# PLE stage rewritten as a three-deep software pipeline with its first input tile loaded early, and start-up weight loading staged around the first activations

A Trainium2 kernel in raw Bass for eight cores, reviewed for correctness before it was run.

## The reference

~~~python
import jax, jax.numpy as jnp
from jax import lax
import numpy as np
D_MODEL = 1024
BATCH = 8
SEQ = 4096
DEPTH = 2
N_MIXERS = 2
D_FF = 2816
D_PLE = 256
CONV_WIDTH = 3
RET_HEADS = 4
RET_QK_DIM = D_MODEL // RET_HEADS
RET_V_DIM = 2 * RET_QK_DIM
RET_CHUNK = 128
ROPE_BASE = 10000.0
NORM_EPS = 1e-6
N_CONV_LAYERS = (DEPTH + N_MIXERS - 1) // N_MIXERS
N_RET_LAYERS = DEPTH // N_MIXERS
N_NORMS = 8
FFN1_PRE, FFN1_POST, MIX_PRE, MIX_POST, FFN2_PRE, FFN2_POST, PLE_PRE, PLE_POST = range(N_NORMS)
kernel_name = "hybrid_shortconv_retention_macaron"
def rmsnorm(x, g):
    xf = x.astype(jnp.float32)
    y = xf * lax.rsqrt(jnp.mean(xf * xf, axis=-1, keepdims=True) + NORM_EPS)
    return (y * g.astype(jnp.float32)).astype(x.dtype)
def swiglu(x, w_gate, w_up, w_down):
    return (jax.nn.silu(x @ w_gate) * (x @ w_up)) @ w_down
def short_conv_mixer(x, w_in, conv_w, w_out):
    T = x.shape[1]
    b, c, h = jnp.split(x @ w_in, 3, axis=-1)
    u = c * h
    u_pad = jnp.pad(u, ((0, 0), (CONV_WIDTH - 1, 0), (0, 0)))
    v = conv_w[0] * u_pad[:, 0:T]
    for k in range(1, CONV_WIDTH):
        v = v + conv_w[k] * u_pad[:, k:k + T]
    return (b * v) @ w_out
def rotary(x, pos):
    half = x.shape[-1] // 2
    inv_freq = 1.0 / (ROPE_BASE ** jnp.linspace(0.0, 1.0, half, dtype=jnp.float32))
    ang = pos.astype(jnp.float32)[:, None] * inv_freq[None, :]
    cos = jnp.cos(ang)[:, None, :]
    sin = jnp.sin(ang)[:, None, :]
    x1, x2 = x[..., :half], x[..., half:]
    return jnp.concatenate([x1 * cos - x2 * sin, x2 * cos + x1 * sin], axis=-1)
def retention_mixer(x, w_in, w_out):
    Bsz, T, _ = x.shape
    H, dk, dv, C = RET_HEADS, RET_QK_DIM, RET_V_DIM, RET_CHUNK
    n_chunks = T // C
    f32 = jnp.float32
    proj = x @ w_in
    q, k, v, g = jnp.split(proj, [H * dk, 2 * H * dk, 2 * H * dk + H * dv], axis=-1)
    pos = jnp.arange(T)
    q = rotary(q.reshape(Bsz, T, H, dk).astype(f32), pos)
    k = rotary(k.reshape(Bsz, T, H, dk).astype(f32), pos) * (dk ** -0.5)
    v = v.reshape(Bsz, T, H, dv).astype(f32)
    log_gamma = jnp.log1p(-jnp.exp2(-5.0 - jnp.arange(H, dtype=f32)))
    idx = jnp.arange(C, dtype=f32)
    diff = idx[:, None] - idx[None, :]
    intra_decay = jnp.where(diff >= 0.0,
                            jnp.exp(log_gamma[:, None, None] * jnp.maximum(diff, 0.0)[None]),
                            0.0)
    q_decay = jnp.exp(log_gamma[:, None] * (idx + 1.0))[None, :, :, None]
    k_decay = jnp.exp(log_gamma[:, None] * (C - 1.0 - idx))[None, :, :, None]
    chunk_decay = jnp.exp(log_gamma * C)[None, :, None, None]
    def to_chunks(a):
        return a.reshape(Bsz, n_chunks, C, H, a.shape[-1]).transpose(1, 0, 3, 2, 4)
    def step(state, qkv):
        qc, kc, vc = qkv
        scores = jnp.einsum('bhid,bhjd->bhij', qc, kc) * intra_decay
        inner = jnp.einsum('bhij,bhje->bhie', scores, vc)
        cross = jnp.einsum('bhid,bhde->bhie', qc * q_decay, state)
        new_state = chunk_decay * state + jnp.einsum('bhjd,bhje->bhde', kc * k_decay, vc)
        return new_state, inner + cross
    state0 = jnp.zeros((Bsz, H, dk, dv), f32)
    _, out = lax.scan(step, state0, (to_chunks(q), to_chunks(k), to_chunks(v)))
    out = out.transpose(1, 0, 3, 2, 4).reshape(Bsz, T, H, dv)
    out = out * lax.rsqrt(jnp.mean(out * out, axis=-1, keepdims=True) + NORM_EPS)
    y = jax.nn.silu(g) * out.reshape(Bsz, T, H * dv).astype(x.dtype)
    return y @ w_out
def setup_inputs(seed: int = 0) -> dict:
    key = jax.random.key(seed)
    ks = jax.random.split(key, 16)
    f32 = jnp.float32
    def w(k, shape, fan_in):
        return jax.random.normal(k, shape, f32) * (fan_in ** -0.5)
    ret_in_width = 2 * RET_HEADS * RET_QK_DIM + 2 * RET_HEADS * RET_V_DIM
    return {
        "x": jax.random.normal(ks[0], (BATCH, SEQ, D_MODEL), f32),
        "p": jax.random.normal(ks[1], (DEPTH, BATCH, SEQ, D_PLE), f32),
        "norm_g": 1.0 + 0.05 * jax.random.normal(ks[2], (DEPTH, N_NORMS, D_MODEL), f32),
        "ffn1_w_gate": w(ks[3], (DEPTH, D_MODEL, D_FF), D_MODEL),
        "ffn1_w_up": w(ks[4], (DEPTH, D_MODEL, D_FF), D_MODEL),
        "ffn1_w_down": w(ks[5], (DEPTH, D_FF, D_MODEL), D_FF),
        "ffn2_w_gate": w(ks[6], (DEPTH, D_MODEL, D_FF), D_MODEL),
        "ffn2_w_up": w(ks[7], (DEPTH, D_MODEL, D_FF), D_MODEL),
        "ffn2_w_down": w(ks[8], (DEPTH, D_FF, D_MODEL), D_FF),
        "conv_w_in": w(ks[9], (N_CONV_LAYERS, D_MODEL, 3 * D_MODEL), D_MODEL),
        "conv_w": w(ks[10], (N_CONV_LAYERS, CONV_WIDTH, D_MODEL), CONV_WIDTH),
        "conv_w_out": w(ks[11], (N_CONV_LAYERS, D_MODEL, D_MODEL), D_MODEL),
        "ret_w_in": w(ks[12], (N_RET_LAYERS, D_MODEL, ret_in_width), D_MODEL),
        "ret_w_out": w(ks[13], (N_RET_LAYERS, RET_HEADS * RET_V_DIM, D_MODEL), RET_HEADS * RET_V_DIM),
        "ple_w_proj": w(ks[14], (DEPTH, D_PLE, D_MODEL), D_PLE),
        "ple_w_gate": w(ks[15], (DEPTH, D_MODEL, D_MODEL), D_MODEL),
    }
def reference(x, p, norm_g, ffn1_w_gate, ffn1_w_up, ffn1_w_down, ffn2_w_gate, ffn2_w_up, ffn2_w_down,
              conv_w_in, conv_w, conv_w_out, ret_w_in, ret_w_out, ple_w_proj, ple_w_gate):
    for i in range(DEPTH):
        g = norm_g[i]
        h = swiglu(rmsnorm(x, g[FFN1_PRE]), ffn1_w_gate[i], ffn1_w_up[i], ffn1_w_down[i])
        x = x + 0.5 * rmsnorm(h, g[FFN1_POST])
        xn = rmsnorm(x, g[MIX_PRE])
        j = i // N_MIXERS
        if i % N_MIXERS == 0:
            h = short_conv_mixer(xn, conv_w_in[j], conv_w[j], conv_w_out[j])
        else:
            h = retention_mixer(xn, ret_w_in[j], ret_w_out[j])
        x = x + rmsnorm(h, g[MIX_POST])
        h = swiglu(rmsnorm(x, g[FFN2_PRE]), ffn2_w_gate[i], ffn2_w_up[i], ffn2_w_down[i])
        x = x + 0.5 * rmsnorm(h, g[FFN2_POST])
        gate = jax.nn.sigmoid(rmsnorm(x, g[PLE_PRE]) @ ple_w_gate[i])
        e = (p[i].astype(x.dtype) @ ple_w_proj[i]) * gate
        x = x + rmsnorm(e, g[PLE_POST])
    return x
~~~

## The kernel before

This version passed the check below.

~~~python
import numpy as np
import concourse.bass as bass
import concourse.mybir as mybir
from concourse.bass_utils import run_bass_kernel_spmd
F32 = mybir.dt.float32
BF16 = mybir.dt.bfloat16
AF = mybir.ActivationFunctionType
ALU = mybir.AluOpType
P = 128
D = 1024
KC = D // P
DFF = 2816
FC = DFF // P
DPLE = 256
TT = 512
NB = TT // P
EPS = 1e-6
H = 4
DK = 256
DV = 512
CH = 128
N_CORES = 8
SEQ = 4096
BLK = 128
UNIT = 1024
SLOT = 2 * UNIT
FFN1_PRE, FFN1_POST, MIX_PRE, MIX_POST, FFN2_PRE, FFN2_POST, PLE_PRE, PLE_POST = range(8)
class View:
    __slots__ = ("ap", "blocks")
    def __init__(self, ap, blocks):
        self.ap = ap
        self.blocks = blocks
class Buf:
    def __init__(self, ap, space, off, shape, esz):
        self.ap, self.space, self.off, self.shape, self.esz = ap, space, off, tuple(shape), esz
        st, acc = [], 1
        for n in reversed(self.shape):
            st.append(acc)
            acc *= n
        self.strides = tuple(reversed(st))
        self.nbytes = acc * esz
        self.cache = {}
    def __getitem__(self, idx):
        if not isinstance(idx, tuple):
            idx = (idx,)
        key = tuple((i.start, i.stop) if isinstance(i, slice) else i for i in idx)
        got = self.cache.get(key)
        if got is not None:
            return got
        idx = idx + (slice(None),) * (len(self.shape) - len(idx))
        rng = []
        for i, n in zip(idx, self.shape):
            if isinstance(i, int):
                rng.append((i, i + 1))
            else:
                a, b, s = i.indices(n)
                assert s == 1
                rng.append((a, b))
        L = 1
        d = len(rng) - 1
        while d >= 0:
            a, b = rng[d]
            if a == 0 and b == self.shape[d]:
                L *= self.shape[d]
                d -= 1
                continue
            break
        starts = [0]
        if d >= 0:
            a, b = rng[d]
            L *= (b - a)
            starts = [a * self.strides[d]]
            for dd in range(d - 1, -1, -1):
                a, b = rng[dd]
                starts = [s0 + i * self.strides[dd] for i in range(a, b) for s0 in starts]
        blk = 2048 if self.space == "ps" else BLK
        blocks = set()
        for s0 in starts:
            lo = (self.off + s0 * self.esz) // blk
            hi = (self.off + (s0 + L) * self.esz - 1) // blk
            for b in range(lo, hi + 1):
                blocks.add((self.space, b))
        v = View(self.ap[(slice(None),) + idx], blocks)
        self.cache[key] = v
        return v
    def all(self):
        return self[tuple(slice(None) for _ in self.shape)]
class Op:
    __slots__ = ("eng", "fn", "deps", "sig", "sem", "val", "inc", "is_dma")
    def __init__(self, eng, fn, is_dma):
        self.eng, self.fn, self.is_dma = eng, fn, is_dma
        self.deps = set()
        self.sig = is_dma
        self.sem = None
        self.val = 0
        self.inc = 16 if is_dma else 1
class Prog:
    ENGS = ("pe", "act", "dve", "pool", "sp")
    NDMA_SEM = 12
    NSEM = {"pool": 8}
    def __init__(self):
        self.ops = {e: [] for e in self.ENGS}
        self.state = {}
        self.dma_count = {e: 0 for e in self.ENGS}
        self.dma_last = {}
    def add(self, eng, fn, reads=(), writes=(), dma=False):
        op = Op(eng, fn, dma)
        deps = op.deps
        st = self.state
        for v in reads:
            for b in v.blocks:
                e = st.get(b)
                if b[0] == "ps":
                    if e is not None:
                        if e[0] is not None and not (e[0].eng == eng and e[2]):
                            deps.add(e[0])
                    continue
                if e is not None and e[0] is not None:
                    deps.add(e[0])
        for v in writes:
            for b in v.blocks:
                e = st.get(b)
                if e is not None:
                    if e[0] is not None:
                        deps.add(e[0])
                    deps.update(e[1])
        for v in reads:
            for b in v.blocks:
                e = st.get(b)
                if b[0] == "ps":
                    st[b] = [op, [], True]
                elif e is None:
                    st[b] = [None, [op]]
                else:
                    e[1].append(op)
        for v in writes:
            for b in v.blocks:
                if b[0] == "ps":
                    st[b] = [op, [], False]
                else:
                    st[b] = [op, []]
        deps.discard(op)
        if dma:
            n = self.dma_count[eng]
            self.dma_count[eng] = n + 1
            nsem = self.NSEM.get(eng, self.NDMA_SEM)
            slot = n % nsem
            prev = self.dma_last.get((eng, slot))
            if prev is not None:
                deps.add(prev)
            self.dma_last[(eng, slot)] = op
            op.sem = (eng, slot)
            op.val = 16 * (n // nsem + 1)
        self.ops[eng].append(op)
        return op
    def finalize(self):
        for e in self.ENGS:
            for op in self.ops[e]:
                for d in op.deps:
                    if d.is_dma:
                        continue
                    if d.eng == "pe" and e == "pe":
                        continue
                    d.sig = True
        for e in self.ENGS:
            cnt = 0
            for op in self.ops[e]:
                if op.is_dma:
                    continue
                if op.sig:
                    cnt += 1
                    op.sem = (e, "c")
                    op.val = cnt
    def emit_engine(self, ename, eng, sems):
        seen = {}
        for op in self.ops[ename]:
            need = {}
            for d in op.deps:
                if (not d.is_dma) and d.eng == "pe" and ename == "pe":
                    continue
                if d.val > need.get(d.sem, 0):
                    need[d.sem] = d.val
            for k, v in need.items():
                if seen.get(k, 0) >= v:
                    continue
                eng.wait_ge(sems[k], v)
                seen[k] = v
            if op.fn is not None:
                ins = op.fn(eng)
                if op.sig:
                    ins.then_inc(sems[op.sem], op.inc)
class Ring:
    def __init__(self, bufs):
        self.bufs = bufs
        self.i = 0
    def next(self):
        b = self.bufs[self.i % len(self.bufs)]
        self.i += 1
        return b
def ffn_units(l, w):
    return [("gu", w, l, f, g) for f in range(FC) for g in (0, 1)] + [("dn", w, l, f) for f in range(FC)]
def conv_units():
    return [("ci", m, j) for m in range(KC) for j in (1, 2, 0)] + [("co", m) for m in range(KC)]
def ple_units(l):
    return [("pg", l, k) for k in range(KC)] + [("pp", l, k) for k in range(2)]
def reta_units():
    out = []
    for h in range(H):
        out += [("rq", h, 0), ("rq", h, 1), ("rk", h, 0), ("rk", h, 1)]
        out += [("rv", h, kp) for kp in range(4)]
    return out
def retb_units():
    return [("rg", c) for c in range(4 * H)] + [("ro", c) for c in range(4 * H)]
NSLOT = 34
SCRA = 13
SCRB = 4
def weight_plan():
    plan = []
    def w(units):
        assert len(units) % 2 == 0
        plan.extend(("w", tuple(units[i:i + 2])) for i in range(0, len(units), 2))
    w(ffn_units(0, 1))
    w(conv_units())
    w(ffn_units(0, 2))
    w(ple_units(0))
    w(ffn_units(1, 1))
    plan.append(("s", "a", SCRA))
    w(reta_units())
    plan.append(("s", "b", SCRB))
    w(retb_units())
    w(ffn_units(1, 2))
    w(ple_units(1))
    return plan
def build(T=SEQ):
    nc = bass.Bass("TRN2", target_bir_lowering=False)
    ntile = T // TT
    pg = Prog()
    plan = weight_plan()
    nw = sum(1 for e in plan if e[0] == "w")
    def din(name, shape):
        return nc.dram_tensor(name, list(shape), F32, kind="ExternalInput").ap()
    x_d = din("x", [T, D])
    pt_d = din("pt", [2, P, 2, T])
    ng_d = din("norm_g", [2, 8, D])
    wp_d = din("wpk", [nw, P, SLOT])
    cw_d = din("cw", [P, 24])
    c_ident = din("c_ident", [P, P])
    c_mask = din("c_mask", [P, H * P])
    c_dk = din("c_dk", [P, H])
    c_eq = din("c_eq", [P, H])
    c_cs = din("c_cs", [P, 3, T])
    y_d = nc.dram_tensor("y", [T, D], F32, kind="ExternalOutput").ap()
    xs_d = nc.dram_tensor("xs", [T, D], F32, kind="Internal").ap()
    xn_d = nc.dram_tensor("xn", [T, D], BF16, kind="Internal").ap()
    os_d = nc.dram_tensor("os", [H, T, DV], BF16, kind="Internal").ap()
    ARENA_BYTES = 207 * 1024
    arena_cm = nc.sbuf_tensor("arena", [P, ARENA_BYTES // 4], F32)
    psum_cm = nc.psum_tensor("ps", [P, 8, 512], F32)
    arena = arena_cm.__enter__()
    psum = psum_cm.__enter__()
    cursor = [0]
    def carve_at(off, shape, dt):
        esz = 4 if dt == F32 else 2
        n = int(np.prod(shape))
        nbytes = n * esz
        assert off % 4 == 0
        ap = arena[:, off // 4:(off + nbytes + 3) // 4]
        if dt == BF16:
            ap = ap.bitcast(BF16)
        if len(shape) == 2:
            ap = ap.rearrange("p (a b) -> p a b", a=shape[0])
        elif len(shape) == 3:
            ap = ap.rearrange("p (a b c) -> p a b c", a=shape[0], b=shape[1])
        return Buf(ap, "sb", off, shape, esz)
    def carve(shape, dt):
        esz = 4 if dt == F32 else 2
        nbytes = int(np.prod(shape)) * esz
        off = cursor[0]
        cursor[0] = (off + nbytes + BLK - 1) // BLK * BLK
        assert cursor[0] <= ARENA_BYTES, ("arena overflow", cursor[0])
        return carve_at(off, shape, dt)
    class Region:
        def __init__(self, off, size):
            self.off, self.end = off, off + size
        def carve(self, shape, dt):
            esz = 4 if dt == F32 else 2
            off = self.off
            self.off = (off + int(np.prod(shape)) * esz + BLK - 1) // BLK * BLK
            assert self.off <= self.end, ("region overflow", self.off - self.end)
            return carve_at(off, shape, dt)
    XB = Ring([carve([D], F32) for _ in range(4)])
    XO = Ring([carve([D], BF16) for _ in range(2)])
    GR = Ring([carve([D], F32) for _ in range(3)])
    JUNK = carve([D], BF16)
    STAT = Ring([carve([1], F32) for _ in range(12)])
    NEGH = carve([1], F32)
    IDB = carve([P], BF16)
    CW = carve([24], F32)
    DKH = carve([H], F32)
    EQ = carve([H], F32)
    SCR_BYTES = 34 * 1024
    scr0 = cursor[0]
    cursor[0] += SCR_BYTES
    ring0 = cursor[0]
    cursor[0] += NSLOT * SLOT * 2
    assert cursor[0] <= ARENA_BYTES, cursor[0]
    print("sbuf bytes used", cursor[0])
    XN = [carve_at(scr0, [KC, TT], BF16), carve_at(scr0 + 8192, [KC, TT], BF16)]
    def scratch(nxn):
        return Region(scr0 + 8192 * nxn, SCR_BYTES - 8192 * nxn)
    PSB = Buf(psum, "ps", 0, [8, 512], 4)
    PSB16 = Buf(psum.bitcast(BF16), "ps", 0, [8, 1024], 2)
    pair_i = [0]
    def pair_next():
        b = 2 * (pair_i[0] % 4)
        pair_i[0] += 1
        return b
    pair_cache = {}
    def pview(b):
        if b not in pair_cache:
            v = PSB[b:b + 2]
            pair_cache[b] = View(v.ap.rearrange("p a b -> p (a b)"), v.blocks)
        return pair_cache[b]
    units = {}
    entry_at = []
    occupant = [None] * NSLOT
    pos = 0
    wi = 0
    for e in plan:
        n = 1 if e[0] == "w" else e[2]
        if pos % NSLOT + n > NSLOT:
            pos += NSLOT - pos % NSLOT
        s = pos % NSLOT
        ent = {"kind": e[0], "slot": s, "n": n, "left": len(e[1]) if e[0] == "w" else 1, "on": False,
               "before": [o for o in occupant[s:s + n] if o is not None]}
        if e[0] == "w":
            ent["src"] = wi
            wi += 1
            for j, u in enumerate(e[1]):
                units[u] = (ent, carve_at(ring0 + (2 * s + j) * UNIT * 2, [UNIT], BF16))
        else:
            units[e[1]] = (ent, Region(ring0 + s * SLOT * 2, n * SLOT * 2))
        for i in range(s, s + n):
            occupant[i] = ent
        entry_at.append(ent)
        pos += n
    w_next = [0]
    def pump(most):
        while w_next[0] < len(entry_at) and most > 0:
            ent = entry_at[w_next[0]]
            if any(o["left"] for o in ent["before"]):
                return
            most -= 1
            if ent["kind"] == "w":
                dst = carve_at(ring0 + ent["slot"] * SLOT * 2, [SLOT], BF16).all()
                src = wp_d[ent["src"]]
                pg.add("pool", lambda g, d=dst, s=src: g.dma_start(out=d.ap, in_=s), writes=[dst], dma=True)
            ent["on"] = True
            w_next[0] += 1
    def unit(u):
        ent, buf = units[u]
        while not ent["on"]:
            n = w_next[0]
            pump(1)
            assert w_next[0] > n, u
        return buf
    def done(u):
        units[u][0]["left"] -= 1
    def mm(out, lhsT, rhs, start, stop):
        return pg.add("pe", lambda t: t.matmul(out.ap, lhsT.ap, rhs.ap, start=start, stop=stop),
                      reads=[lhsT, rhs], writes=[out])
    def tr(out, in_, ident):
        return pg.add("pe", lambda t: t.transpose(out.ap, in_.ap, ident.ap), reads=[in_, ident], writes=[out])
    def act(out, in_, func, scale=1.0, accum=None):
        rd, wr = [in_], [out]
        sc = scale
        if isinstance(scale, View):
            rd.append(scale)
            sc = scale.ap
        if accum is not None:
            wr.append(accum)
            f = lambda a: a.activation(out.ap, in_.ap, func, scale=sc, accum_out=accum.ap)
        else:
            f = lambda a: a.activation(out.ap, in_.ap, func, scale=sc)
        return pg.add("act", f, reads=rd, writes=wr)
    def tt(out, in0, in1, op, eng="dve"):
        return pg.add(eng, lambda v: v.tensor_tensor(out=out.ap, in0=in0.ap, in1=in1.ap, op=op),
                      reads=[in0, in1], writes=[out])
    def stt(out, in0, scalar, in1, op0, op1):
        rd = [in0, in1]
        sc = scalar
        if isinstance(scalar, View):
            rd.append(scalar)
            sc = scalar.ap
        return pg.add("dve", lambda v: v.scalar_tensor_tensor(out=out.ap, in0=in0.ap, scalar=sc, in1=in1.ap,
                                                              op0=op0, op1=op1), reads=rd, writes=[out])
    def rsq(out, in_, add):
        rd = [in_]
        sc = add
        if isinstance(add, View):
            rd.append(add)
            sc = add.ap
        t = STAT.next().all()
        pg.add("pool", lambda g: g.tensor_scalar(out=t.ap, in0=in_.ap, scalar1=sc, scalar2=None, op0=ALU.add),
               reads=rd, writes=[t])
        return pg.add("pool", lambda g: g.tensor_tensor(out=out.ap, in0=t.ap, in1=NEGH.all().ap, op=ALU.pow),
                      reads=[t, NEGH.all()], writes=[out])
    def vcopy(out, in_):
        return pg.add("dve", lambda v: v.tensor_copy(out=out.ap, in_=in_.ap), reads=[in_], writes=[out])
    def dma(eng, out, in_):
        o = out.ap if isinstance(out, View) else out
        i = in_.ap if isinstance(in_, View) else in_
        return pg.add(eng, lambda s: s.dma_start(out=o, in_=i), reads=[in_] if isinstance(in_, View) else [],
                      writes=[out] if isinstance(out, View) else [], dma=True)
    def dma_t(out, in_):
        return pg.add("sp", lambda s: s.dma_start_transpose(out=out.ap, in_=in_.ap), reads=[in_], writes=[out], dma=True)
    def xs_v(bi):
        return View(xs_d[bi * P:(bi + 1) * P, :], {("xs", bi)})
    def xn_v(b0, n=1):
        return View(xn_d[b0 * P:(b0 + n) * P, :], {("xn", b0 + i) for i in range(n)})
    def os_v(h, t):
        return View(os_d[h, t * TT:(t + 1) * TT, :], {("os", h, t)})
    pend = []
    def later(n, fn):
        pend.append([n, fn])
    def tick():
        pump(2)
        for q in pend:
            q[0] -= 1
        due = [q for q in pend if q[0] <= 0]
        pend[:] = [q for q in pend if q[0] > 0]
        for q in due:
            q[1]()
    def flush():
        while pend:
            tick()
    def load_gain(l, n):
        g = GR.next().all()
        src = ng_d[l, n].partition_broadcast(P)
        dma("sp", g, src)
        return g
    def load_xn(t, i):
        dma_t(XN[i].all(), xn_v(t * NB, NB))
    def load_x(bi, src):
        xb = XB.next().all()
        dma("sp", xb, src[bi * P:(bi + 1) * P, :] if src is x_d else xs_v(bi))
        return xb
    def prenorm(xb, bi, gpre):
        ms = STAT.next().all()
        act(JUNK.all(), xb, AF.Square, scale=1.0 / 32.0, accum=ms)
        rs = STAT.next().all()
        rsq(rs, ms, EPS)
        xo = XO.next().all()
        stt(xo, xb, rs, gpre, ALU.mult, ALU.mult)
        dma("sp", xn_v(bi), xo)
    out_dmas = []
    class Stage:
        def __init__(self, half, gpost, gpre, src, last):
            self.k = 2.0 if half else 1.0
            self.gpost, self.gpre, self.src, self.last = gpost, gpre, src, last
            self.xb = {}
        def load(self, bi):
            self.xb[bi] = load_x(bi, self.src)
        def rstd(self, y):
            ms = STAT.next().all()
            act(JUNK.all(), y, AF.Square, scale=self.k / 32.0, accum=ms)
            rs = STAT.next().all()
            rsq(rs, ms, self.k * self.k * EPS)
            return rs
        def post(self, bi, y, eng="dve"):
            rs = self.rstd(y)
            stt(y, y, rs, self.gpost, ALU.mult, ALU.mult)
            xb = self.xb[bi]
            tt(xb, y, xb, ALU.add, eng=eng)
        def tail(self, bi):
            xb = self.xb.pop(bi)
            if self.last:
                out_dmas.append(dma("sp", y_d[bi * P:(bi + 1) * P, :], xb))
                return
            dma("sp", xs_v(bi), xb)
            prenorm(xb, bi, self.gpre)
    def ffn(l, w, st, nxt, first=None):
        sc = scratch(1)
        Hh = sc.carve([FC, TT], BF16)
        SG = Ring([sc.carve([TT], F32) for _ in range(2)])
        xn = XN[0]
        for t in range(ntile):
            end = t == ntile - 1
            for f in range(FC):
                b = pair_next()
                for g in (0, 1):
                    wt = unit(("gu", w, l, f, g))
                    for k in range(KC):
                        mm(PSB[b + g], wt[k * P:(k + 1) * P], xn[k], k == 0, k == KC - 1)
                if end:
                    for g in (0, 1):
                        done(("gu", w, l, f, g))
                sg = SG.next().all()
                act(sg, PSB[b], AF.Silu)
                tt(Hh[f], sg, PSB[b + 1], ALU.mult)
                tick()
                if first is not None and not end and f % 3 == 1 and f < 12:
                    first((t + 1) * NB + f // 3)
                if f >= 13 and f % 2 == 1 and f < 21:
                    st.load(t * NB + (f - 13) // 2)
            if not end:
                load_xn(t + 1, 0)
            else:
                nxt()
            for n in range(NB):
                b = pair_next()
                for f in range(FC):
                    wt = unit(("dn", w, l, f))
                    for hf in range(2):
                        mm(PSB[b + hf], Hh[f, n * P:(n + 1) * P], wt[hf * 512:(hf + 1) * 512], f == 0, f == FC - 1)
                    if end and n == NB - 1:
                        done(("dn", w, l, f))
                bi = t * NB + n
                st.post(bi, pview(b))
                later(1, lambda bi=bi: st.tail(bi))
                if n < NB - 1:
                    tick()
    def conv(st, nxt):
        sc = scratch(2)
        BV = sc.carve([KC, TT], BF16)
        U = Ring([sc.carve([TT + 2], F32) for _ in range(2)])
        TMP = Ring([sc.carve([TT], F32) for _ in range(2)])
        HALO = sc.carve([KC, 2], F32)
        pg.add("dve", lambda v: v.memset(HALO.all().ap, 0.0), writes=[HALO.all()])
        for t in range(ntile):
            end = t == ntile - 1
            xn = XN[t % 2]
            if end:
                nxt()
            else:
                load_xn(t + 1, (t + 1) % 2)
            bbp = None
            for m in range(KC):
                b = pair_next()
                if m % 2 == 0:
                    bbp = pair_next()
                bank = {1: b, 2: b + 1, 0: bbp + m % 2}
                for j in (1, 2, 0):
                    wt = unit(("ci", m, j))
                    for k in range(KC):
                        mm(PSB[bank[j]], wt[k * P:(k + 1) * P], xn[k], k == 0, k == KC - 1)
                    if end:
                        done(("ci", m, j))
                cs = TMP.next().all()
                act(cs, PSB[bank[1]], AF.Copy)
                u = U.next()
                vcopy(u[0:2], HALO[m])
                tt(u[2:TT + 2], cs, PSB[bank[2]], ALU.mult)
                act(cs, u[2:TT + 2], AF.Copy, scale=CW[16 + m:17 + m])
                vcopy(HALO[m], u[TT:TT + 2])
                stt(cs, u[1:TT + 1], CW[8 + m:9 + m], cs, ALU.mult, ALU.add)
                stt(cs, u[0:TT], CW[m:m + 1], cs, ALU.mult, ALU.add)
                tt(BV[m], cs, PSB[bank[0]], ALU.mult)
                tick()
                if m >= 3 and m < 7:
                    st.load(t * NB + m - 3)
            for n in range(NB):
                b = pair_next()
                for m in range(KC):
                    wt = unit(("co", m))
                    for hf in range(2):
                        mm(PSB[b + hf], BV[m, n * P:(n + 1) * P], wt[hf * 512:(hf + 1) * 512], m == 0, m == KC - 1)
                    if end and n == NB - 1:
                        done(("co", m))
                bi = t * NB + n
                st.post(bi, pview(b))
                tick()
                later(1, lambda bi=bi: st.tail(bi))
    def ple(l, st, nxt):
        sc = scratch(2)
        PT = Ring([sc.carve([2, TT], BF16) for _ in range(2)])
        EB = Ring([sc.carve([D], F32) for _ in range(3)])
        def load_p(t):
            pt = PT.next()
            dma("pool", pt.all(), pt_d[l, :, :, t * TT:(t + 1) * TT])
            return pt
        pts = {0: load_p(0)}
        for t in range(ntile):
            end = t == ntile - 1
            xn = XN[t % 2]
            if end:
                nxt()
            else:
                load_xn(t + 1, (t + 1) % 2)
                pts[t + 1] = load_p(t + 1)
            pt = pts.pop(t)
            for n in range(NB):
                bi = t * NB + n
                tsl = slice(n * P, (n + 1) * P)
                fin = end and n == NB - 1
                bg, be = pair_next(), pair_next()
                for k in range(KC):
                    wt = unit(("pg", l, k))
                    for hf in range(2):
                        mm(PSB[bg + hf], xn[k, tsl], wt[hf * 512:(hf + 1) * 512], k == 0, k == KC - 1)
                    if fin:
                        done(("pg", l, k))
                for k in range(2):
                    wt = unit(("pp", l, k))
                    for hf in range(2):
                        mm(PSB[be + hf], pt[k, tsl], wt[hf * 512:(hf + 1) * 512], k == 0, k == 1)
                    if fin:
                        done(("pp", l, k))
                eb = EB.next().all()
                act(eb, pview(bg), AF.Sigmoid)
                tick()
                st.load(bi)
                tt(eb, eb, pview(be), ALU.mult)
                def norm(bi=bi, eb=eb):
                    st.post(bi, eb, eng="pool")
                    later(1, lambda: st.tail(bi))
                later(1, norm)
    def ret_ready():
        R = unit("a")
        S = [R.carve([2 * DV], F32) for _ in range(H)]
        Sb = [R.carve([2, DV], BF16) for _ in range(H)]
        RB = R.carve([2, TT], F32)
        ON = Ring([R.carve([NB, DV], BF16) for _ in range(2)])
        CS = Ring([R.carve([3, TT], F32) for _ in range(2)])
        MASK = R.carve([H, P], F32)
        ST = Ring([R.carve([P], BF16) for _ in range(2)])
        KT = Ring([R.carve([2 * P], BF16) for _ in range(2)])
        dma("sp", MASK.all(), c_mask.rearrange("p (h i) -> p h i", h=H))
        def cs_load(t):
            cs = CS.next()
            dma("sp", cs.all(), c_cs[:, :, t * TT:(t + 1) * TT])
            return cs
        return S, Sb, RB, ON, MASK, ST, KT, cs_load, cs_load(0)
    def ret_a(ready):
        S, Sb, RB, ON, MASK, ST, KT, cs_load, cs0 = ready
        sc = scratch(2)
        QKV = Ring([(sc.carve([2, TT], BF16), sc.carve([2, TT], BF16), sc.carve([NB, DV], BF16)) for _ in range(2)])
        RC = sc.carve([TT], F32)
        OT = None
        gam_c = [float(np.float32(1.0 - 2.0 ** (-5 - h)) ** np.float32(CH)) for h in range(H)]
        BS, BD = 0, 6
        BO = [1, 2]
        pj = [0]
        cst = {0: cs0}
        qkv = {}
        GROUPS = ("q", "v0", "k", "v1")
        def load_o(t):
            for h in range(H):
                dma_t(OT[4 * h:4 * h + 4], os_v(h, t))
        def half(t, h, g, j):
            nonlocal OT
            end = t == ntile - 1
            kind = GROUPS[g]
            if g == 0 and j == 0:
                qkv[(t, h)] = QKV.next()
                if h == 0:
                    if end:
                        load_xn(0, 0)
                        OT = unit("b").carve([4 * H, TT], BF16)
                        load_o(0)
                    else:
                        load_xn(t + 1, (t + 1) % 2)
                        cst[t + 1] = cs_load(t + 1)
            xn = XN[t % 2]
            q, k_, v = qkv[(t, h)]
            bank = PSB[3 + pj[0] % 3]
            pj[0] += 1
            cs = cst[t]
            if kind in ("q", "k"):
                u = ("rq" if kind == "q" else "rk", h, j)
                wt = unit(u)
                for k in range(KC):
                    mm(bank, wt[k * P:(k + 1) * P], xn[k], k == 0, k == KC - 1)
                if end:
                    done(u)
                dst = q if kind == "q" else k_
                if j == 0:
                    return [lambda: tt(RB[0], bank, cs[1], ALU.mult), lambda: tt(RC.all(), bank, cs[0], ALU.mult)]
                def rot():
                    tt(bank, bank, cs[0], ALU.mult)
                    tt(dst[1], bank, RB[0], ALU.add)
                    tt(dst[0], RC.all(), RB[1], ALU.add)
                return [lambda: tt(RB[1], bank, cs[2], ALU.mult), rot]
            n = (2 if kind == "v1" else 0) + j
            for k in range(KC):
                wt = unit(("rv", h, k // 2))
                mm(bank, xn[k, n * P:(n + 1) * P], wt[(k % 2) * 512:(k % 2) * 512 + 512], k == 0, k == KC - 1)
            if end and n == NB - 1:
                for kp in range(4):
                    done(("rv", h, kp))
            return lambda: act(v[n], bank, AF.Copy)
        heads = [(t, h) for t in range(ntile) for h in range(H)]
        for g in range(4):
            for j in range(2):
                r = half(0, 0, g, j)
                for f in (r if g in (0, 2) else [r]):
                    f()
        rot2, scale_o, store_o = None, None, None
        for i, (t, h) in enumerate(heads):
            q, k_, v = qkv[(t, h)]
            on = ON.next()
            for n in range(NB):
                nx = heads[i + 1] if i + 1 < len(heads) else None
                turn = n in (0, 2)
                bo = PSB[BO[n % 2]]
                tsl = slice(n * P, (n + 1) * P)
                zero = t == 0 and n == 0
                for dc in range(2):
                    mm(PSB[BS, 0:P], k_[dc, tsl], q[dc, tsl], dc == 0, dc == 1)
                for dc in range(2):
                    tr(PSB16[BS, 512 + dc * P:512 + (dc + 1) * P], k_[dc, tsl], IDB.all())
                if rot2 is not None:
                    rot2[0]()
                st_ = ST.next().all()
                tt(st_, PSB[BS, 0:P], MASK[h], ALU.mult)
                if rot2 is not None:
                    rot2[1]()
                    rot2 = None
                kt = KT.next()
                act(kt.all(), PSB16[BS, 512:512 + 2 * P], AF.Copy, scale=DKH[h:h + 1])
                if scale_o is not None:
                    scale_o()
                    if store_o is not None:
                        store_o()
                        store_o = None
                r = half(nx[0], nx[1], n, 0) if nx else None
                if r is not None:
                    if turn:
                        r[0]()
                    else:
                        r()
                for dc in range(2):
                    mm(PSB[BD + dc], kt[dc * P:(dc + 1) * P], v[n], True, True)
                if not zero:
                    for dc in range(2):
                        mm(bo, q[dc, tsl], Sb[h][dc], dc == 0, False)
                mm(bo, st_, v[n], zero, True)
                if zero:
                    vcopy(S[h].all(), pview(BD))
                else:
                    stt(S[h].all(), S[h].all(), gam_c[h], pview(BD), ALU.mult, ALU.add)
                if r is not None and turn:
                    r[1]()
                ms = STAT.next().all()
                act(JUNK[0:DV], bo, AF.Square, scale=float(DV ** -0.5), accum=ms)
                rs = STAT.next().all()
                rsq(rs, ms, EQ[h:h + 1])
                act(View(Sb[h].all().ap.rearrange("p a b -> p (a b)"), Sb[h].all().blocks), S[h].all(), AF.Copy)
                r = half(nx[0], nx[1], n, 1) if nx else None
                if r is not None:
                    if turn:
                        rot2 = r
                    else:
                        r()
                def scale_o(on=on, n=n, bo=bo, rs=rs):
                    act(on[n], bo, AF.Copy, scale=rs)
                pump(2)
            def store_o(on=on, h=h, t=t):
                ov = os_v(h, t)
                dma("sp", View(ov.ap.rearrange("(n p) e -> p n e", p=P), ov.blocks), on.all())
            qkv.pop((t, h))
        scale_o()
        store_o()
        done("a")
        return OT, load_o
    def ret_b(st, OT, load_o, nxt):
        sc = scratch(1)
        YR = sc.carve([4 * H, TT], BF16)
        SG = Ring([sc.carve([TT], F32) for _ in range(4)])
        xn = XN[0]
        for t in range(ntile):
            end = t == ntile - 1
            b = None
            for c in range(4 * H):
                if c % 2 == 0:
                    b = pair_next()
                wt = unit(("rg", c))
                for k in range(KC):
                    mm(PSB[b + c % 2], wt[k * P:(k + 1) * P], xn[k], k == 0, k == KC - 1)
                if end:
                    done(("rg", c))
                sg = SG.next().all()
                act(sg, PSB[b + c % 2], AF.Silu)
                tt(YR[c], sg, OT[c], ALU.mult)
                if c % 3 == 2:
                    tick()
                if c >= 6 and c % 2 == 0 and c < 14:
                    st.load(t * NB + (c - 6) // 2)
            if not end:
                load_xn(t + 1, 0)
                load_o(t + 1)
            else:
                nxt()
                done("b")
            for n in range(NB):
                b = pair_next()
                for c in range(4 * H):
                    wt = unit(("ro", c))
                    for hf in range(2):
                        mm(PSB[b + hf], YR[c, n * P:(n + 1) * P], wt[hf * 512:(hf + 1) * 512], c == 0, c == 4 * H - 1)
                    if end and n == NB - 1:
                        done(("ro", c))
                bi = t * NB + n
                st.post(bi, pview(b))
                tick()
                later(1, lambda bi=bi: st.tail(bi))
    pg.add("dve", lambda v: v.memset(NEGH.all().ap, -0.5), writes=[NEGH.all()])
    g0 = load_gain(0, FFN1_PRE)
    def pre_first(bi):
        xb = load_x(bi, x_d)
        prenorm(xb, bi, g0)
    for n in range(NB):
        pre_first(n)
    load_xn(0, 0)
    dma("pool", IDB.all(), c_ident)
    dma("sp", CW.all(), cw_d)
    dma("sp", DKH.all(), c_dk)
    dma("sp", EQ.all(), c_eq)
    pump(NSLOT)
    subs = [("ffn", 0, 1, FFN1_POST, (0, MIX_PRE)), ("conv", 0, 0, MIX_POST, (0, FFN2_PRE)),
            ("ffn", 0, 2, FFN2_POST, (0, PLE_PRE)), ("ple", 0, 0, PLE_POST, (1, FFN1_PRE)),
            ("ffn", 1, 1, FFN1_POST, (1, MIX_PRE)), ("ret", 1, 0, MIX_POST, (1, FFN2_PRE)),
            ("ffn", 1, 2, FFN2_POST, (1, PLE_PRE)), ("ple", 1, 0, PLE_POST, None)]
    ready_n = []
    for i, (kind, l, w, npost, pre) in enumerate(subs):
        last = pre is None
        gpost = load_gain(l, npost)
        ready = ready_n.pop() if ready_n else None
        after = subs[i + 1][0] if not last else None
        def nxt(after=after, l2=subs[i + 1][1] if not last else 0):
            load_xn(0, 0)
            if after == "ret":
                ready_n.append(ret_ready())
        gpre = None if last else load_gain(*pre)
        st = Stage(kind == "ffn", gpost, gpre, x_d if i == 0 else xs_d, last)
        n_ = (lambda: None) if last else nxt
        if kind == "ffn":
            ffn(l, w, st, n_, pre_first if i == 0 else None)
        elif kind == "conv":
            conv(st, n_)
        elif kind == "ple":
            ple(l, st, n_)
        else:
            OT, load_o = ret_a(ready)
            ret_b(st, OT, load_o, n_)
        flush()
    assert w_next[0] == len(entry_at)
    fin = pg.add("sp", None)
    fin.deps.update(out_dmas)
    pg.finalize()
    sem_cms = []
    sems = {}
    def mksem(key, name):
        cm = nc.semaphore(name)
        sem_cms.append(cm)
        sems[key] = cm.__enter__()
    for e in ("pe", "act", "dve", "pool", "sp"):
        mksem((e, "c"), "c_" + e)
    for e in ("pool", "sp"):
        for s_ in range(Prog.NDMA_SEM):
            mksem((e, s_), "d_%s_%d" % (e, s_))
    with nc.Block() as block:
        @block.tensor
        def _(t):
            pg.emit_engine("pe", t, sems)
        @block.scalar
        def _(a):
            pg.emit_engine("act", a, sems)
        @block.vector
        def _(v):
            pg.emit_engine("dve", v, sems)
        @block.gpsimd
        def _(g):
            pg.emit_engine("pool", g, sems)
        @block.sync
        def _(s):
            pg.emit_engine("sp", s, sems)
    for cm in reversed(sem_cms):
        cm.__exit__(None, None, None)
    psum_cm.__exit__(None, None, None)
    arena_cm.__exit__(None, None, None)
    return nc
def make_consts(T):
    f32 = np.float32
    gam = np.array([1.0 - 2.0 ** (-5 - h) for h in range(H)], dtype=np.float64)
    idx = np.arange(CH, dtype=np.float64)
    mask = np.zeros((P, H, P), dtype=f32)
    eq = np.zeros((P, H), dtype=f32)
    dk = np.zeros((P, H), dtype=f32)
    for h in range(H):
        m = np.where(idx[None, :] >= idx[:, None], gam[h] ** -(idx[:, None] + 1.0), 0.0) * (DK ** -0.5)
        mask[:, h, :] = m.astype(f32)
        eq[:, h] = (EPS / gam[h] ** (2.0 * (idx + 1.0))).astype(f32)
        dk[:, h] = (gam[h] ** (CH - 1.0 - idx) * (DK ** -0.5)).astype(f32)
    half = DK // 2
    inv_freq = (1.0 / (np.float32(10000.0) ** np.linspace(0.0, 1.0, half, dtype=f32))).astype(f32)
    pos = np.arange(T, dtype=f32)
    ang = (inv_freq[:, None] * pos[None, :]).astype(f32)
    cs = np.stack([np.cos(ang), np.sin(ang), -np.sin(ang)], axis=1).astype(f32)
    return {"c_ident": np.eye(P, dtype=f32), "c_mask": mask.reshape(P, H * P), "c_dk": dk, "c_eq": eq, "c_cs": cs}
def pack_weights(w):
    out = []
    def cols(m, c0, n):
        return m[:, c0:c0 + n].reshape(-1, P, n).transpose(1, 0, 2).reshape(P, -1)
    def one(u):
        k = u[0]
        if k == "gu":
            m = w["ffn%d_w_%s" % (u[1], "up" if u[4] else "gate")][u[2]]
            return cols(m, u[3] * P, P)
        if k == "dn":
            return w["ffn%d_w_down" % u[1]][u[2]][u[3] * P:(u[3] + 1) * P]
        if k == "ci":
            return cols(w["conv_w_in"][0], u[2] * D + u[1] * P, P)
        if k == "co":
            return w["conv_w_out"][0][u[1] * P:(u[1] + 1) * P]
        if k == "pg":
            return w["ple_w_gate"][u[1]][u[2] * P:(u[2] + 1) * P]
        if k == "pp":
            return w["ple_w_proj"][u[1]][u[2] * P:(u[2] + 1) * P]
        rin = w["ret_w_in"][0]
        if k == "rq":
            return cols(rin, u[1] * DK + u[2] * P, P)
        if k == "rk":
            return cols(rin, H * DK + u[1] * DK + u[2] * P, P)
        if k == "rv":
            m = rin[u[2] * 2 * P:(u[2] + 1) * 2 * P]
            return cols(m, 2 * H * DK + u[1] * DV, DV)
        if k == "rg":
            return cols(rin, 2 * H * DK + H * DV + u[1] * P, P)
        return w["ret_w_out"][0][u[1] * P:(u[1] + 1) * P]
    for e in weight_plan():
        if e[0] == "w":
            out.append(np.concatenate([one(u) for u in e[1]], axis=1))
    return np.ascontiguousarray(np.stack(out))
_WNAMES = ["ffn1_w_gate", "ffn1_w_up", "ffn1_w_down", "ffn2_w_gate", "ffn2_w_up", "ffn2_w_down",
           "conv_w_in", "conv_w_out", "ret_w_in", "ret_w_out", "ple_w_proj", "ple_w_gate"]
def in_maps_of(inputs, T, cores):
    f32 = np.float32
    shared = make_consts(T)
    shared["wpk"] = pack_weights({k: np.asarray(inputs[k], dtype=f32) for k in _WNAMES})
    shared["norm_g"] = np.ascontiguousarray(np.asarray(inputs["norm_g"], dtype=f32))
    cw = np.asarray(inputs["conv_w"], dtype=f32)[0]
    shared["cw"] = np.ascontiguousarray(cw.reshape(3 * KC, P).T)
    x = np.asarray(inputs["x"], dtype=f32)
    p = np.asarray(inputs["p"], dtype=f32)
    maps = []
    for c in range(cores):
        m = dict(shared)
        m["x"] = np.ascontiguousarray(x[c][:T])
        m["pt"] = np.ascontiguousarray(p[:, c, :T].transpose(0, 2, 1).reshape(2, 2, P, T).transpose(0, 2, 1, 3))
        maps.append(m)
    return maps
def kernel(**inputs):
    nc = build(SEQ)
    res = run_bass_kernel_spmd(nc, in_maps_of(inputs, SEQ, N_CORES), core_ids=list(range(N_CORES)), trace=False)
    out = np.stack([np.asarray(r["y"]) for r in res.results], axis=0)
    return out.astype(np.float32)
~~~

## The change

The PLE stage becomes one flat loop over 128-row blocks. In each trip the matmuls and gating of block i overlap the post-norm, residual add and store of block i-1 and the pre-norm of block i-2. Its first `p` tile is fetched while the preceding FFN finishes, into scratch that the FFN no longer needs. At kernel start the four `x` loads are issued first, six weight entries follow, and four more are held until the first transposed activation load has landed; the remaining weights stream in through the regular ticks.

~~~diff
--- before.py
+++ after.py
@@ -344,18 +344,20 @@
             occupant[i] = ent
         entry_at.append(ent)
         pos += n
     w_next = [0]
-    def pump(most):
+    def pump(most, held=None):
         while w_next[0] < len(entry_at) and most > 0:
             ent = entry_at[w_next[0]]
             if any(o["left"] for o in ent["before"]):
                 return
             most -= 1
             if ent["kind"] == "w":
                 dst = carve_at(ring0 + ent["slot"] * SLOT * 2, [SLOT], BF16).all()
                 src = wp_d[ent["src"]]
-                pg.add("pool", lambda g, d=dst, s=src: g.dma_start(out=d.ap, in_=s), writes=[dst], dma=True)
+                op = pg.add("pool", lambda g, d=dst, s=src: g.dma_start(out=d.ap, in_=s), writes=[dst], dma=True)
+                if held is not None:
+                    op.deps.add(held)
             ent["on"] = True
             w_next[0] += 1
     def unit(u):
         ent, buf = units[u]
@@ -439,21 +441,25 @@
         src = ng_d[l, n].partition_broadcast(P)
         dma("sp", g, src)
         return g
     def load_xn(t, i):
-        dma_t(XN[i].all(), xn_v(t * NB, NB))
+        return dma_t(XN[i].all(), xn_v(t * NB, NB))
     def load_x(bi, src):
         xb = XB.next().all()
         dma("sp", xb, src[bi * P:(bi + 1) * P, :] if src is x_d else xs_v(bi))
         return xb
-    def prenorm(xb, bi, gpre):
+    def pre_rstd(xb):
         ms = STAT.next().all()
         act(JUNK.all(), xb, AF.Square, scale=1.0 / 32.0, accum=ms)
         rs = STAT.next().all()
         rsq(rs, ms, EPS)
+        return rs
+    def pre_scale(xb, bi, rs, gpre):
         xo = XO.next().all()
         stt(xo, xb, rs, gpre, ALU.mult, ALU.mult)
         dma("sp", xn_v(bi), xo)
+    def prenorm(xb, bi, gpre):
+        pre_scale(xb, bi, pre_rstd(xb), gpre)
     out_dmas = []
     class Stage:
         def __init__(self, half, gpost, gpre, src, last):
             self.k = 2.0 if half else 1.0
@@ -466,8 +472,13 @@
             act(JUNK.all(), y, AF.Square, scale=self.k / 32.0, accum=ms)
             rs = STAT.next().all()
             rsq(rs, ms, self.k * self.k * EPS)
             return rs
+        def store(self, bi):
+            if self.last:
+                out_dmas.append(dma("sp", y_d[bi * P:(bi + 1) * P, :], self.xb[bi]))
+            else:
+                dma("sp", xs_v(bi), self.xb[bi])
         def post(self, bi, y, eng="dve"):
             rs = self.rstd(y)
             stt(y, y, rs, self.gpost, ALU.mult, ALU.mult)
             xb = self.xb[bi]
@@ -570,28 +581,36 @@
                 bi = t * NB + n
                 st.post(bi, pview(b))
                 tick()
                 later(1, lambda bi=bi: st.tail(bi))
-    def ple(l, st, nxt):
+    def ple_ready(l):
         sc = scratch(2)
-        PT = Ring([sc.carve([2, TT], BF16) for _ in range(2)])
         EB = Ring([sc.carve([D], F32) for _ in range(3)])
-        def load_p(t):
-            pt = PT.next()
-            dma("pool", pt.all(), pt_d[l, :, :, t * TT:(t + 1) * TT])
-            return pt
-        pts = {0: load_p(0)}
-        for t in range(ntile):
+        PT = Ring([carve_at(scr0 + SCR_BYTES - (2 - i) * 2048, [2, TT], BF16) for i in range(2)])
+        return EB, PT, ple_p(l, PT, 0)
+    def ple_p(l, PT, t):
+        pt = PT.next()
+        dma("pool", pt.all(), pt_d[l, :, :, t * TT:(t + 1) * TT])
+        return pt
+    def ple(l, st, ready, nxt):
+        EB, PT, pt = ready
+        last = st.last
+        nblk = ntile * NB
+        ebs, rsa, rsb = {}, {}, {}
+        st.load(0)
+        st.load(1)
+        ptn = None
+        for i in range(nblk + 3):
+            t, n = divmod(i, NB)
             end = t == ntile - 1
-            xn = XN[t % 2]
-            if end:
-                nxt()
-            else:
-                load_xn(t + 1, (t + 1) % 2)
-                pts[t + 1] = load_p(t + 1)
-            pt = pts.pop(t)
-            for n in range(NB):
-                bi = t * NB + n
+            on = i < nblk
+            if on:
+                if n == 0:
+                    if t:
+                        pt = ptn
+                    if not end:
+                        ptn = ple_p(l, PT, t + 1)
+                xn = XN[t % 2]
                 tsl = slice(n * P, (n + 1) * P)
                 fin = end and n == NB - 1
                 bg, be = pair_next(), pair_next()
                 for k in range(KC):
@@ -605,17 +624,32 @@
                     for hf in range(2):
                         mm(PSB[be + hf], pt[k, tsl], wt[hf * 512:(hf + 1) * 512], k == 0, k == 1)
                     if fin:
                         done(("pp", l, k))
-                eb = EB.next().all()
-                act(eb, pview(bg), AF.Sigmoid)
-                tick()
-                st.load(bi)
-                tt(eb, eb, pview(be), ALU.mult)
-                def norm(bi=bi, eb=eb):
-                    st.post(bi, eb, eng="pool")
-                    later(1, lambda: st.tail(bi))
-                later(1, norm)
+            a, b = i - 1, i - 2
+            if 0 <= a < nblk:
+                rsa[a] = st.rstd(ebs[a])
+            if on:
+                ebs[i] = EB.next().all()
+                act(ebs[i], pview(bg), AF.Sigmoid)
+            if not last and 0 <= b < nblk:
+                rsb[b] = pre_rstd(st.xb[b])
+            if on:
+                tt(ebs[i], ebs[i], pview(be), ALU.mult)
+            if 0 <= a < nblk:
+                y, xb = ebs.pop(a), st.xb[a]
+                stt(y, y, rsa.pop(a), st.gpost, ALU.mult, ALU.mult)
+                tt(xb, y, xb, ALU.add)
+                st.store(a)
+            if not last and 0 <= b < nblk:
+                pre_scale(st.xb.pop(b), b, rsb.pop(b), st.gpre)
+            if i + 2 < nblk:
+                st.load(i + 2)
+            if on and n == 0:
+                if end:
+                    nxt()
+                else:
+                    load_xn(t + 1, (t + 1) % 2)
     def ret_ready():
         R = unit("a")
         S = [R.carve([2 * DV], F32) for _ in range(H)]
         Sb = [R.carve([2, DV], BF16) for _ in range(H)]
@@ -808,16 +842,18 @@
     g0 = load_gain(0, FFN1_PRE)
     def pre_first(bi):
         xb = load_x(bi, x_d)
         prenorm(xb, bi, g0)
+    first = [load_x(n, x_d) for n in range(NB)]
+    pump(6)
     for n in range(NB):
-        pre_first(n)
-    load_xn(0, 0)
-    dma("pool", IDB.all(), c_ident)
+        prenorm(first[n], n, g0)
+    held = load_xn(0, 0)
+    pump(4, held)
     dma("sp", CW.all(), cw_d)
     dma("sp", DKH.all(), c_dk)
     dma("sp", EQ.all(), c_eq)
-    pump(NSLOT)
+    dma("pool", IDB.all(), c_ident)
     subs = [("ffn", 0, 1, FFN1_POST, (0, MIX_PRE)), ("conv", 0, 0, MIX_POST, (0, FFN2_PRE)),
             ("ffn", 0, 2, FFN2_POST, (0, PLE_PRE)), ("ple", 0, 0, PLE_POST, (1, FFN1_PRE)),
             ("ffn", 1, 1, FFN1_POST, (1, MIX_PRE)), ("ret", 1, 0, MIX_POST, (1, FFN2_PRE)),
             ("ffn", 1, 2, FFN2_POST, (1, PLE_PRE)), ("ple", 1, 0, PLE_POST, None)]
@@ -828,8 +864,10 @@
         ready = ready_n.pop() if ready_n else None
         after = subs[i + 1][0] if not last else None
         def nxt(after=after, l2=subs[i + 1][1] if not last else 0):
             load_xn(0, 0)
+            if after == "ple":
+                ready_n.append(ple_ready(l2))
             if after == "ret":
                 ready_n.append(ret_ready())
         gpre = None if last else load_gain(*pre)
         st = Stage(kind == "ffn", gpost, gpre, x_d if i == 0 else xs_d, last)
@@ -838,9 +876,9 @@
             ffn(l, w, st, n_, pre_first if i == 0 else None)
         elif kind == "conv":
             conv(st, n_)
         elif kind == "ple":
-            ple(l, st, n_)
+            ple(l, st, ready, n_)
         else:
             OT, load_o = ret_a(ready)
             ret_b(st, OT, load_o, n_)
         flush()
~~~

## The check

The check is the build for the chip, then a run in the instruction-level simulator with its race detector on. The run must end, and the outputs must be finite and agree with the reference within bounds. The ways it can end:

A. it passes
B. a data race: two accesses to the same memory (SBUF, PSUM or DRAM) that nothing orders, a PSUM bank conflict among them
C. a semaphore race: a wait that different increments can meet, or an increment or clear that is not ordered with a wait and can change what the wait sees
D. deadlock or hang: instructions wait on each other for ever, whether the build finds the cycle, the simulator stops, or the run times out
E. NaN or inf turns up in an output or on the way
F. wrong values: finite, but they differ from the reference by more than the check allows
G. a read of memory that was never written or still holds another tile's data, or an access out of bounds
H. the build refuses the kernel: no space, an operand or instruction that the hardware rules do not allow, or a check of the builder such as low-precision accumulation
I. the chip stops the program with an error

## The review, before the run

**Ordering model.** `Prog.add` takes dependencies from block state in the order of the calls, so each edge points to an op added earlier. Each engine emits in that same order, so no cycle can form. The one new hand-made edge is `op.deps.add(held)`. `held` is the SP transpose load, added before `pump(4, held)`. On the Pool queue the order is six DMAs, then the four blocks' `rsq` pairs that `held` needs, then the four held DMAs. Pool therefore never waits for something behind it.

**Semaphores.** `held` is SP DMA number 9 (one gain, four loads, four stores before it), so it is slot 9, value 16. The next SP DMA on that slot is number 21, which itself waits on `held`. Pool slots wrap at 8 through `dma_last`, so entries nine and ten wait on the first two. No wait can be met by another DMA's increments.

**Weight ring.** Ten entries replace 34 at start. FFN f needs entry f and each tick adds two, so all are in early, and `unit` pumps on demand in any case. The new `ple` never calls `tick`, so nothing is prefetched there. `unit` asserts only if `before` still has `left`, which depends on `done` calls alone and only falls. FFN(1,1) occupies positions 87–119 over 53–85, all finished by the end of PLE 0. The closing `w_next` assertion holds because the last entry is PLE 1's `pp` pair, which is used.

**PT over FFN scratch (least trusted).** FFN scratch is 26624 bytes: `Hh` takes 22528 and `SG` 4096, filling it exactly.
- `PT` sits at scr0+30720 and scr0+32768, exactly the two `SG` buffers.
- `nxt()` runs after the last tile's f loop, and the down projection reads only `Hh`. The DMA thus waits on the last `SG` readers, and no later `SG` write follows.
- `EB` spans scr0+16384 to 28672, clear of `PT`. Its overlap with `Hh` and that of `XN[1]` are block-tracked.

**PT ring.** `pt = ptn` precedes the next `ple_p`, so tile t+1 goes to the buffer of tile t-1, whose matmuls are already added. Guard `on` keeps the drain trips from loading, and `end` keeps the last tile from loading a next one.

**XB ring of 4.** Trip i holds blocks i-2 to i+1. `st.load(i + 2)` reuses the buffer of i-2 after `pre_scale(st.xb.pop(b)...)`, and its store came one trip earlier. In the last stage only that store matters.

**EB and STAT.** Two `EB` buffers are live out of three. Six `STAT` slots are used per trip out of twelve, and each `rs` is consumed in its own trip.

**DRAM xn.** `load_xn(t + 1, ...)` is added at i = 4t, before the stage overwrites those blocks at i = block+2. On the last tile `nxt()` runs at i = 28. It reads xn blocks 0–3, written at i = 2 to 5, into `XN[0]` while tile 7 uses `XN[1]`.

**DRAM xs.** Each block is loaded before `st.store` rewrites it, and both are tracked by `("xs", bi)`.

**Drain.** The range runs to nblk+2, so block 31 is stored at i = 32 and pre-normed at i = 33. For the last stage `out_dmas` collects all 32 stores.

**PSUM.** Two pairs per block out of four. ACT reads `bg`, VectorE reads `be`, and the writer two trips later depends on those readers. Start and stop flags are unchanged.

**Numerics and legality.** The norm formulas are the same; the residual add moves from Pool to VectorE on two fp32 SBUF tensors. `ready_n` is filled by the FFN before each PLE and popped by that PLE, with the right `l2`. `IDB` still loads long before retention.

A 0.91, B 0.02, C 0.01, D 0.02, E 0.005, F 0.02, G 0.005, H 0.005, I 0.005

Forecast: A

## The result

The version passed the check. It also gave the right result on a Trainium2 chip.

## Why

The pass rests on one rule in `Prog.add`: an op depends on the ops already added whose accesses to the same blocks conflict with its own, and every engine emits in that order. No cycle can form, and conflicting accesses to tracked blocks are ordered. The tracker only enforces the order in which the code is written, however. The open question is therefore whether each moved call still stands on the right side of its neighbours.

**First `p` tile.** `ple_ready` is called from `nxt()`, after the gate/up loop of the FFN's last tile but before its down-projection matmuls are added. The load must not touch `Hh`. FFN scratch starts at scr0+8192. `Hh` takes 22×512×2 = 22528 bytes, up to scr0+30720, and the two `SG` buffers fill the rest to scr0+34816.

`carve_at(scr0 + SCR_BYTES - (2 - i) * 2048, ...)` puts `PT` at scr0+30720 and scr0+32768, exactly on `SG`. Every `tt(Hh[f], sg, ...)` precedes `nxt()`, so the DMA waits for the last one that read its buffer (f = 20 for the first `PT` buffer), and nothing in that FFN uses `SG` again.

Carving `PT` from the region after `EB` would have put the first buffer at scr0+28672, on `Hh[20]` and `Hh[21]`. The down projection would then have waited for the DMA and multiplied `p` data: wrong values, with no race to report. This variant was not run.

**`XB` ring of four.** Trip i loads block i+2 into the buffer of block i-2. The load follows `pre_scale(st.xb.pop(b), ...)`, and the store of i-2 was added one trip earlier by `st.store(a)`. Had `st.load(i + 2)` stood above `pre_scale`, the pre-norm would have scaled the wrong block, again in perfect order. Not run.

**In-place `xn` and `xs`.** `load_xn(t + 1, ...)` is added at i = 4t. The first of the blocks it reads, 4t+4, is overwritten by `pre_scale` at i = 4t+6. The last-tile `nxt()` is added at i = 28 and reads blocks 0 to 3, written at i = 2 to 5. Block a of `xs` is loaded before `st.store(a)` rewrites it.

**Rings and drain.** Two of the three `EB` buffers are live at a time. `pt = ptn` comes before the next `ple_p`, so tile t+1 takes the buffer of tile t-1, whose matmuls are already added. With 32 blocks the last store is at i = 32 and the last pre-norm at i = 33. Trip 34 does nothing. A range ending at 32 would have lost the final pre-norm in the first PLE.

**Start-up.** `held` is the tenth SP DMA, slot 9, value 16. On the Pool queue the order is six weight DMAs, then the `rsq` pairs on which `held` depends, then the four held DMAs. The held DMAs wait on `held`, and what `held` needs from Pool comes earlier in the queue, so Pool waits there but does not deadlock. Moving `pump(4, held)` above the `prenorm` loop is impossible as written, since `held` does not exist yet.

**Weight ring.** FFN trip f needs entry f. Ten entries are loaded, each `tick` adds up to two, and `unit` pumps on demand. The new `ple` has no `tick`, which affects only prefetching.

The evidence is one passing version with no ablation. It does not show which of these orders has timing slack, nor whether the change is faster.

## On a chip

The Trainium skill's page "DMA: Bandwidth & Descriptors" says that transposing DMAs from two streams can silently corrupt each other. In the code every `dma_start_transpose` is issued from SP, so there is one stream, and the version did give the right result on a Trainium2 chip.

## The review in hindsight

The forecast was right. The deciding step was the "PT over FFN scratch" paragraph. It added up the sizes, found `PT` "exactly the two `SG` buffers", and set that beside the place of the call: "`nxt()` runs after the last tile's f loop, and the down projection reads only `Hh`." That closes the place where the `p` load was moved ahead of readers of neighbouring bytes.

The `XB`, `xn`, `xs`, other ring and drain paragraphs cover the remaining moves in `ple`, and the slot arithmetic for `held` is correct.

One thing is left unsaid. The review calls overlaps "block-tracked" as if that settled them. Tracking gives an order; it does not show that the order is the wanted one. For `EB` and `XN[1]` the conclusion still holds, because both are first written inside `ple`, after all down-projection matmuls have been added. The range also has one empty last trip, which is harmless.

## What to carry to other kernels

When dependencies are derived from the order of calls, moving a load earlier is safe only if every reader and writer of the old bytes has already been added; otherwise, where the tracker covers those bytes, the result is wrong values rather than a race. Add up the byte ranges of the new buffer against everything still to be read or written. In a software pipeline, write out for one trip which blocks each ring holds, and check that the reload follows the last use and that the drain trips reach the final block.
